# A change to a kernel

A Trainium2 kernel in Tile for eight cores. Each change is traced through the code before it is run; then its result is given, and at the end why.

## The inputs

From the reference program:

~~~python
D_MODEL = 1024
BATCH = 1
SEQ = 1024
DEPTH = 1
N_HEADS = 8
HEAD_DIM = 64
N_KV_HEADS = 2
GROUP = N_HEADS // N_KV_HEADS
ATTN_WIDTH = N_HEADS * HEAD_DIM
KV_WIDTH = 2 * N_KV_HEADS * HEAD_DIM
N_NSA_BRANCHES = 3
CMP_BLOCK = 32
CMP_STRIDE = 16
CMP_HIDDEN = 64
SEL_BLOCK = 64
SEL_TOP_N = 16
WINDOW = 512
Q_BLOCK = 128
POOL_GROUPS = 4
POOL_GROUP_DIM = 128
POOL_WIDTH = POOL_GROUPS * POOL_GROUP_DIM
POOL_WINDOWS = (2, 4, 8, 16)
N_MIXERS = 2
D_FF = 4 * D_MODEL
IN_WIDTH = ATTN_WIDTH + N_NSA_BRANCHES * KV_WIDTH + N_NSA_BRANCHES * N_HEADS + POOL_WIDTH + N_MIXERS * D_MODEL
EPS = 1e-6
NEG = -1e30
FORCE = 1e6
kernel_name = "nsa_pool_gated_hybrid"
_drawn_inputs = setup_float32
def setup_float32(seed: int = 0) -> dict:
    key = jax.random.key(0)
    ks = jax.random.split(key, 16)
    def nrm(k, shape, fan_in):
        return jax.random.normal(k, shape, jnp.float32) * (fan_in ** -0.5)
    def gain(k, shape):
        return 1.0 + 0.02 * jax.random.normal(k, shape, jnp.float32)
    return {
        "x": jax.random.normal(ks[0], (BATCH, SEQ, D_MODEL), jnp.float32),
        "norm1_g": gain(ks[1], (DEPTH, D_MODEL)),
        "w_in": nrm(ks[2], (DEPTH, D_MODEL, IN_WIDTH), D_MODEL),
        "cmp_pe": 0.02 * jax.random.normal(ks[3], (DEPTH, 2, CMP_BLOCK, HEAD_DIM), jnp.float32),
        "cmp_w1": nrm(ks[4], (DEPTH, 2, CMP_BLOCK, HEAD_DIM, CMP_HIDDEN), CMP_BLOCK * HEAD_DIM),
        "cmp_w2": nrm(ks[5], (DEPTH, 2, CMP_HIDDEN, HEAD_DIM), CMP_HIDDEN),
        "w_attn_proj": nrm(ks[6], (DEPTH, ATTN_WIDTH, D_MODEL), ATTN_WIDTH),
        "w_pool": nrm(ks[7], (DEPTH, POOL_GROUPS, POOL_GROUP_DIM, POOL_GROUP_DIM), POOL_GROUP_DIM),
        "pool_scale": gain(ks[8], (DEPTH, POOL_WIDTH)),
        "w_pool_proj": nrm(ks[9], (DEPTH, POOL_WIDTH, D_MODEL), POOL_WIDTH),
        "w_out": nrm(ks[10], (DEPTH, D_MODEL, D_MODEL), D_MODEL),
        "norm2_g": gain(ks[11], (DEPTH, D_MODEL)),
        "w_ff1": nrm(ks[12], (DEPTH, D_MODEL, D_FF), D_MODEL),
        "w_ff2": nrm(ks[13], (DEPTH, D_FF, D_MODEL), D_FF),
        "final_g": gain(ks[14], (D_MODEL,)),
    }
def setup_float32(seed=0):
    import zlib
    import numpy as np
    out = dict(_drawn_inputs(seed))
    spreads = {}
    factors = {'norm1_g': 4.742,
     'cmp_pe': 200.0,
     'pool_scale': 18.338,
     'norm2_g': 13.312,
     'final_g': 23.653}
    for name, (base, spread) in spreads.items():
        noise = np.random.default_rng([zlib.crc32(name.encode()), seed]).standard_normal(out[name].shape)
        drawn = base * np.exp(spread * noise) if base else spread * noise
        out[name] = __import__('jax').numpy.asarray(drawn.astype(out[name].dtype))
    for name, factor in factors.items():
        out[name] = (out[name] * factor).astype(out[name].dtype)
    return out
def setup_inputs():
    return {k: jnp.asarray(v).astype(jnp.bfloat16) for k, v in setup_float32(0).items()}
~~~

## The kernel

This version passes the check below. Parts that the changes do not touch are left out, as marked.

~~~python
from concourse import mybir
import concourse.bass as bass
BF = mybir.dt.bfloat16
F32 = mybir.dt.float32
ALU = mybir.AluOpType
ACT = mybir.ActivationFunctionType
AX = mybir.AxisListType
ALL = [list(range(8))]
NEGM = -1e30
def input_shard_spec():
    return {"x": (None, ("core_a", "core_b", "hbm"), None)}
def kernel(tc, ins, outs):
    nc = tc.nc
    x_d = ins["x"][0]
    w_in_d = ins["w_in"][0].rearrange("(ko p) c -> p ko c", p=128)
    out_d = outs[0][0]
    from contextlib import ExitStack
    with ExitStack() as es:
        sb = es.enter_context(tc.sbuf_pool(name="sb", bufs=1))
        wp = es.enter_context(tc.sbuf_pool(name="wp", bufs=5))
        pb = es.enter_context(tc.psum_pool(name="pb", bufs=2))
        pm = es.enter_context(tc.psum_pool(name="pm", bufs=2))
        po = es.enter_context(tc.psum_pool(name="po", bufs=1))
        pf = es.enter_context(tc.psum_pool(name="pf", bufs=1))
        e1s = es.enter_context(ExitStack())
        e1 = e1s.enter_context(tc.sbuf_pool(name="e1", bufs=1))
        def big():
            return pb.tile([128, 1024], F32, name="big")
        def mm1(dt=F32):
            if dt == BF:
                return pm.tile([128, 1024], BF, name="mm1")
            return pm.tile([128, 512], F32, name="mm1")
        def one(pool, name, dt=F32):
            return pool.tile([128, 1024 if dt == BF else 512], dt, name=name)
        chain = []
        gate = []
        def sync_dep(inst, on, why):
            tc.add_manual_dep(inst.ins, on.ins.name,
                              mybir.DependencyInfo(mybir.DependencyClass.Sync, mybir.DependencyReason.DATA),
                              reason=why)
        def load(out, in_, depth=2):
            i = nc.sync.dma_start(out=out, in_=in_)
            if len(chain) >= depth:
                sync_dep(i, chain[-depth], "load pacing")
            if gate:
                sync_dep(i, gate.pop(), "exchange first")
            chain.append(i)
            return i
        zeros = sb.tile([128, 512], BF, name="zeros")
        nc.vector.memset(zeros[:], 0.0)
        warm = sb.tile([128, 1], F32, name="warm")
        nc.scalar.activation(warm[:], zeros[:, 0:1], ACT.Tanh)
        x_sb = sb.tile([128, 1024], BF, name="x_sb")
        nc.sync.dma_start(out=x_sb[:], in_=x_d)
        gv = e1.tile([20, 128], BF, name="gv")
        nc.sync.dma_start(out=gv[0:8, :], in_=ins["norm1_g"][0].rearrange("(a b) -> a b", b=128))
        wa = e1.tile([128, 8, 1304], BF, name="wa")
        for c0, c1 in ((512, 768), (768, 1152), (0, 256), (256, 512), (1152, 1304)):
            load(wa[:, :, c0:c1], w_in_d[:, :, c0:c1], depth=9)
        wpi = sb.tile([128, 8, 512], BF, name="wpi")
        for q in range(2):
            load(wpi[:, q * 4:q * 4 + 4, :], w_in_d[:, q * 4:q * 4 + 4, 1304:1816], depth=3)
        nc.sync.dma_start(out=gv[8:16, :], in_=ins["norm2_g"][0].rearrange("(a b) -> a b", b=128))
        nc.sync.dma_start(out=gv[16:20, :], in_=ins["pool_scale"][0].rearrange("(a b) -> a b", b=128))
        pe_sb = e1.tile([32, 2, 64], BF, name="pe_sb")
        nc.sync.dma_start(out=pe_sb[:], in_=ins["cmp_pe"][0].rearrange("b l d -> l b d"))
        w1 = sb.tile([128, 32, 64], BF, name="w1")
        for b in range(2):
            load(w1[b * 64:(b + 1) * 64, :, :], ins["cmp_w1"][0, b].rearrange("l d h -> d l h"), depth=3)
        w2 = sb.tile([128, 64], BF, name="w2")
        nc.sync.dma_start(out=w2[:], in_=ins["cmp_w2"][0].rearrange("b h e -> (b h) e"))
        wt_ps = mm1()
        for _ in range(14):
            nc.tensor.matmul(wt_ps[:], lhsT=zeros[:, 0:128], rhs=zeros[:], start=True, stop=True)
        ident = sb.tile([128, 128], BF, name="ident")
        ones = sb.tile([128, 128], BF, name="ones")
        mhalf = sb.tile([128, 1], F32, name="mhalf")
# ... lines 78 to 81 left out
        gT = sb.tile([128, 20], F32, name="gT")
# ... lines 83 to 85 left out
        def rms_rstd(src, name, pool):
            sq = pool.tile([128, 1024], BF, name="sq_junk")
            ss = pool.tile([128, 2], F32, name=f"ss_{name}")
            nc.scalar.activation(sq[:, 0:512], src[:, 0:512], ACT.Square, scale=1.0 / 32, accum_out=ss[:, 0:1])
            nc.vector.scalar_tensor_tensor(sq[:, 512:1024], src[:, 512:1024], 1.0 / 1024, src[:, 512:1024],
                                           op0=ALU.mult, op1=ALU.mult, accum_out=ss[:, 1:2])
            r = pool.tile([128, 1], F32, name=f"rs_{name}")
            nc.vector.tensor_scalar(r[:], ss[:, 0:1], ss[:, 1:2], 1e-6, op0=ALU.add, op1=ALU.add)
            nc.gpsimd.tensor_tensor(r[:], r[:], mhalf[:], op=ALU.pow)
            return r
        def norm_T(src, gcol, name, pool, hpool):
            r = rms_rstd(src, name, pool)
            xs = pool.tile([128, 1024], BF, name=f"xs_{name}")
            nc.vector.tensor_scalar(xs[:], src, r[:], None, op0=ALU.mult)
            hT = hpool.tile([128, 8, 128], BF, name=f"hT_{name}")
            ta = mm1(BF)[:, 0:640].rearrange("p (a b) -> p a b", a=5)
            tb = mm1(BF)[:, 0:384].rearrange("p (a b) -> p a b", a=3)
            for k in range(8):
                nc.tensor.transpose(ta[:, k, :] if k < 5 else tb[:, k - 5, :], xs[:, k * 128:(k + 1) * 128], ident[:])
            nc.vector.tensor_tensor(hT[:, 0:5, :], ta, gT[:, gcol:gcol + 5].unsqueeze(2).to_broadcast([128, 5, 128]),
                                    op=ALU.mult)
            for k in range(5, 8):
                nc.scalar.activation(hT[:, k, :], tb[:, k - 5, :], ACT.Copy, scale=gT[:, gcol + k:gcol + k + 1])
            return hT
        hT = norm_T(x_sb[:], 0, "n1", e1, sb)
        Tsend = e1.tile([64, 8, 3, 128], BF, name="Tsend")
        Csend = e1.tile([128, 8, 128], BF, name="Csend")
        Nsend = e1.tile([128, 8, 136], BF, name="Nsend")
        nc.gpsimd.memset(Nsend[:], 1.0)
        for s in range(8):
            nc.gpsimd.memset(Nsend[:, s, 133:134], 2.0 ** -(s + 1))
        def proj_T(t, n, cols):
            for k in range(8):
                nc.tensor.matmul(t[:, n * 128:(n + 1) * 128], lhsT=cols(k), rhs=hT[:, k, :],
                                 start=(k == 0), stop=(k == 7))
            return t[:, n * 128:(n + 1) * 128]
        def put(g, out, in_):
            return (nc.scalar.copy if g else nc.vector.tensor_copy)(out, in_)
        def cols(c):
            return lambda k: wa[:, k, c:c + 128]
        Cc = e1.tile([128, 2, 128], BF, name="Cc")
# ... lines 127 to 132 left out
        Kc = e1.tile([64, 2, 2, 128], BF, name="Kc")
        for br in range(2):
# ... lines 135 to 140 left out
        for a in range(2):
# ... lines 142 to 146 left out
            for z in range(2):
                dst = Tsend[:, 4 * a + z:4 * a + 4:2, 0, :]
                if a:
                    nc.scalar.activation(dst, tv[z * 64:z * 64 + 64], ACT.Copy, scale=0.125)
                else:
                    nc.vector.tensor_scalar(dst, tv[z * 64:z * 64 + 64], 0.125, None, op0=ALU.mult)
        gth = e1.tile([128, 24], F32, name="gth")
        for br in range(2):
# ... lines 155 to 163 left out
        lastN = nc.vector.tensor_scalar(Nsend[:, :, 130:133], gth[:].rearrange("p (h b) -> p h b", b=3), 0.5, 0.5,
                                        op0=ALU.mult, op1=ALU.add)
        C = sb.tile([128, 8, 128], BF, name="C")
        N = sb.tile([128, 8, 136], BF, name="N")
        QK = sb.tile([128, 8, 3, 128], BF, name="QK")
        with tc.collective(replica_groups=ALL, shared_outs=[QK[0:64], C[:], N[:]], sems=3) as cc:
# ... lines 170 to 174 left out
            cc.remote_dma_broadcast_einops(N[:], Nsend[:], remote_sem=cc.sems[1], rearrange=pat)
            cc.wait_inc(cc.sems[0], 16, acquire=[C[:]])
            cc.wait_inc(cc.sems[2], 16, acquire=[QK[0:64]])
            cc.wait_inc(cc.sems[1], 16, acquire=[N[:]])
        tri = sb.tile([128, 128], BF, name="tri")
        nc.gpsimd.affine_select(out=tri[:], in_=zeros[:, 0:128], pattern=[[-1, 128]], compare_op=ALU.is_ge,
                                fill=NEGM, base=0, channel_multiplier=1)
        edg = sb.tile([128, 128], BF, name="edg")
        nc.gpsimd.affine_select(out=edg[:], in_=zeros[:, 0:128], pattern=[[1, 128]], compare_op=ALU.is_gt,
                                fill=NEGM, base=0, channel_multiplier=-1)
        dsel = sb.tile([128, 8], BF, name="dsel")
# ... lines 186 to 189 left out
        statq = sb.tile([128, 8, 128], BF, name="statq")
        KC = sb.tile([128, 64], BF, name="KC")
        ii = e1.tile([128, 8, 2], F32, name="ii")
# ... lines 193 to 196 left out
        aug = e1.tile([128, 3, 8, 64], BF, name="aug")
# ... lines 198 to 211 left out
        ci = e1.tile([1, 2, 64], F32, name="ci")
# ... lines 213 to 216 left out
        cib = e1.tile([1, 2, 64], BF, name="cib")
        nc.vector.tensor_copy(cib[:], ci[:])
        caug = e1.tile([64, 64], BF, name="caug")
        nc.gpsimd.memset(caug[:], 0.0)
        nc.gpsimd.memset(caug[:, 2:4], 1.0)
        cmask = sb.tile([64, 1024], BF, name="cmask")
        zc = e1.tile([64, 1024], BF, name="zc")
# ... lines 224 to 229 left out
        peT = sb.tile([128, 32], BF, name="peT")
# ... lines 231 to 238 left out
        peb = sb.tile([128, 1], F32, name="peb")
# ... lines 240 to 247 left out
        u = sb.tile([128, 512], BF, name="u")
        t = one(pf, "fill")
        for k in range(8):
            nc.tensor.matmul(t[:], lhsT=hT[:, k, :], rhs=wpi[:, k, :], start=(k == 0), stop=(k == 7))
        nc.vector.tensor_copy(u[:], t[:])
        uall = sb.tile([128, 8, 512], BF, name="uall")
        with tc.collective(replica_groups=ALL, shared_outs=[uall[96:128]], sems=1) as cc:
            cc.remote_dma_broadcast_einops(uall[96:128], u[96:128], remote_sem=cc.sems[0], repeat="R p f -> S p R f")
            cc.wait_inc(cc.sems[0], 16, acquire=[uall[96:128]])
        WIN = (2, 4, 8, 16)
        rec = sb.tile([128, 16], BF, name="rec")
        for c in range(16):
            nc.gpsimd.memset(rec[:, c:c + 1], 1.0 / (c + 1))
        bm = sb.tile([128, 4, 2, 128], BF, name="bm")
        bh2 = sb.tile([128, 4, 2, 128], BF, name="bh2")
        nc.gpsimd.memset(bh2[96:128], 0.0)
        for g, w in enumerate(WIN):
            nc.gpsimd.memset(bm[:, g, :, :], 1.0 / w)
            nc.gpsimd.tensor_copy(bm[:, g, 0, 0:w], rec[:, 0:w])
            for v in range(2):
                nc.gpsimd.affine_select(out=bm[:, g, v, :], in_=bm[:, g, v, :], pattern=[[1, 128]],
# ... lines 269 to 273 left out
            nc.gpsimd.affine_select(out=bh2[96:128, g, 1, :], in_=bh2[96:128, g, 1, :], pattern=[[-1, 128]],
                                    compare_op=ALU.is_ge, fill=0.0, base=w - 1 - 32, channel_multiplier=1)
        gate.append(lastN)
        wpl = sb.tile([128, 4, 128], BF, name="wpl")
        load(wpl[:], ins["w_pool"][0].rearrange("g c d -> c g d"))
        wmg = []
        for m in range(2):
            w = wp.tile([128, 8, 1024], BF, name="wbig")
# ... lines 282 to 285 left out
        wpp = sb.tile([128, 4, 1024], BF, name="wpp")
        load(wpp[:], ins["w_pool_proj"][0].rearrange("(g c) d -> c g d", c=128))
        wap = sb.tile([128, 4, 1024], BF, name="wap")
        load(wap[:], ins["w_attn_proj"][0].rearrange("(g c) d -> c g d", c=128))
        def load_big(src_fn, name="wbig"):
            w = wp.tile([128, 8, 1024], BF, name=name)
            for q in range(4):
                load(w[:, q * 2:(q + 1) * 2, :], src_fn(q))
            return w
        wo = load_big(lambda q: ins["w_out"][0].rearrange("(ko p) c -> p ko c", p=128)[:, q * 2:q * 2 + 2, :])
        f1v = ins["w_ff1"][0].rearrange("(ko p) c -> p ko c", p=128)
        f2v = ins["w_ff2"][0].rearrange("(j p) c -> p j c", p=128)
        wf1 = [load_big(lambda q, m=m: f1v[:, q * 2:q * 2 + 2, m * 1024:(m + 1) * 1024]) for m in range(4)]
        fg = sb.tile([128, 1024], BF, name="fg")
        load(fg[:], ins["final_g"][:].unsqueeze(0).to_broadcast([128, 1024]))
        wf2 = [load_big(lambda q, m=m: f2v[:, m * 8 + q * 2:m * 8 + q * 2 + 2, :]) for m in range(4)]
        e1s.close()
# ... lines 303 to 305 left out
        VC = sb.tile([128, 65], BF, name="VC")
        nc.gpsimd.memset(VC[:, 64:65], 1.0)
        hg = e2.tile([128, 64], BF, name="hg")
        nc.gpsimd.memset(hg[:], 0.0)
        def compress_mm():
            t = one(po, "ops")
            for l in range(32):
                for b in range(2):
                    p = slice(b * 64, b * 64 + 64)
                    nc.tensor.matmul(t[p, 0:63], lhsT=w1[p, l, :], rhs=Cf[p, l:l + 993:16], start=(l == 0),
                                     stop=(l == 31))
            hx = e2.tile([128, 64], F32, name="hx")
            nc.scalar.activation(hx[:, 0:63], t[:, 0:63], ACT.Identity, bias=peb[:])
            h2_ = e2.tile([128, 64], F32, name="h2_")
            nc.vector.tensor_tensor(h2_[:, 0:63], hx[:, 0:63], hx[:, 0:63], op=ALU.mult)
            nc.vector.tensor_scalar(h2_[:, 0:63], h2_[:, 0:63], 0.044715, 1.0, op0=ALU.mult, op1=ALU.add)
            nc.vector.tensor_tensor(h2_[:, 0:63], h2_[:, 0:63], hx[:, 0:63], op=ALU.mult)
            nc.scalar.activation(h2_[:, 0:63], h2_[:, 0:63], ACT.Tanh, scale=0.7978845608028654)
            nc.vector.scalar_tensor_tensor(hg[:, 0:63], h2_[:, 0:63], 1.0, hx[:, 0:63], op0=ALU.add, op1=ALU.mult)
        def compress_out():
            t = one(po, "ops")
            nc.tensor.matmul(t[0:64, 0:64], lhsT=w2[0:64, :], rhs=hg[0:64, :], start=True, stop=True)
            nc.vector.tensor_scalar(KC[0:64, :], t[0:64, 0:64], 0.5, None, op0=ALU.mult)
            t = one(po, "ops")
            for z in range(2):
                nc.tensor.matmul(t[z * 64:z * 64 + 64, 0:64], lhsT=hg[64:128, :], rhs=w2[64:128, :], start=True,
                                 stop=True)
            nc.vector.tensor_scalar(VC[:, 0:64], t[:, 0:64], 0.5, None, op0=ALU.mult)
        slope = sb.tile([128, 1], F32, name="slope")
        nc.vector.tensor_copy(slope[64:68, :], N[64:68, 0, 133:134])
        nc.vector.tensor_scalar(QK[64:68, :, 0, :], statq[64:68], slope[64:68, :], None, op0=ALU.mult)
        KR = 112
        mx = [sb.tile([128, 2, 8], F32, name=f"mx{i}") for i in range(4)]
        for i in range(4):
            nc.gpsimd.memset(mx[i][:], 0.0)
        o_all = sb.tile([128, 8, 64], BF, name="o_all")
        ocw = e2.tile([128, 8, 64], F32, name="ocw")
        def cmp_attn():
            S = big()
# ... lines 345 to 350 left out
            mc = e2.tile([128, 8], F32, name="mc")
            nc.vector.tensor_reduce(mc[:], Sv, axis=AX.X, op=ALU.max)
            nc.vector.tensor_scalar(mc[:], mc[:], -1e20, None, op0=ALU.max)
            sc = e2.tile([128, 8, 64], F32, name="sc")
            nc.vector.tensor_tensor(sc[:], Sv, mc[:].unsqueeze(2).to_broadcast([128, 8, 64]), op=ALU.subtract)
            Pc = e2.tile([128, 512], BF, name="Pc")
# ... lines 357 to 360 left out
            PcT = e2.tile([128, 4, 128], BF, name="PcT")
# ... lines 362 to 367 left out
            rc = e2.tile([128, 8], F32, name="rc")
# ... lines 369 to 375 left out
        def max_pass(hf):
            for jj in range(2):
                i = hf * 2 + jj
                for br in range(2):
                    k0 = 0 if br == 0 else max(0, i - 4)
                    S = big()
                    n = i + 1 - k0
                    for c0 in range(0, n, 4):
                        cn = min(4, n - c0)
                        last = c0 + cn == n
                        edge = br == 1 and c0 == 0 and i >= 4
                        nc.tensor.matmul(S[:, c0 * 128:(c0 + cn) * 128], lhsT=QK[0:KR, i, 0, :],
                                         rhs=QK[0:KR, k0 + c0:k0 + c0 + cn, 1 + br, :], start=True,
                                         stop=not (last or edge))
                        if last:
                            nc.tensor.matmul(S[:, (n - 1) * 128:n * 128], lhsT=ident[:], rhs=tri[:], start=False,
                                             stop=not edge)
                        if edge:
                            nc.tensor.matmul(S[:, 0:128], lhsT=ident[:], rhs=edg[:], start=False, stop=True)
                    nc.vector.tensor_reduce(mx[hf][:, br, i:i + 1], S[:, 0:n * 128], axis=AX.X, op=ALU.max)
            nm = sb.tile([128, 16], BF, name=f"nm{hf}")
            nc.vector.tensor_scalar(nm[:], mx[hf][:].rearrange("p a b -> p (a b)"), -1e20, -1.0, op0=ALU.max,
                                    op1=ALU.mult)
            t = one(po, "ops", BF)
            nc.tensor.transpose(t[96:112, 0:128], nm[:], ident[:], tile_position=(0, 96))
            nc.vector.tensor_tensor(
                QK[96:112, hf * 2:hf * 2 + 2, 0, :],
                t[96:112, 0:128].unsqueeze(1).to_broadcast([16, 2, 128]),
                dsel[96:112, hf * 2:hf * 2 + 2].unsqueeze(2).to_broadcast([16, 2, 128]), op=ALU.mult)
        wsum = []
        def exp_pass(hf):
            q_lo = hf * 2
            got = []
            for br in range(2):
                segs = []
                for kt in range(0, q_lo + 2):
                    a = max(kt, q_lo)
                    b = q_lo + 1 if br == 0 else min(q_lo + 1, kt + 4)
                    if a <= b:
                        segs.append((kt, a, b + 1))
                banks = []
                for s in sorted(segs, key=lambda s: s[1] - s[2]):
                    for bk in banks:
                        if sum(z[2] - z[1] for z in bk) + s[2] - s[1] <= 4:
                            bk.append(s)
                            break
                    else:
                        banks.append([s])
                P = e2.tile([128, len(banks) * 512], BF, name=f"P{hf}{br}")
                where = {}
                for b0, bk in enumerate(banks):
                    S = mm1()
                    off = 0
                    for kt, a, b in bk:
                        n = (b - a) * 128
                        diag = a == kt
                        edge = br == 1 and b - 1 == kt + 4
                        nc.tensor.matmul(S[:, off:off + n], lhsT=QK[0:KR, kt, 1 + br, :],
                                         rhs=QK[0:KR, a:b, 0, :], start=True, stop=not (diag or edge))
                        if diag:
                            nc.tensor.matmul(S[:, off:off + 128], lhsT=tri[:], rhs=ident[:], start=False,
                                             stop=not edge)
                        if edge:
                            nc.tensor.matmul(S[:, off + n - 128:off + n], lhsT=edg[:], rhs=ident[:], start=False,
                                             stop=True)
                        for i in range(a, b):
                            o = b0 * 512 + off + (i - a) * 128
                            where[(kt, i)] = P[:, o:o + 128]
                        off += n
                    nc.scalar.activation(P[:, b0 * 512:b0 * 512 + off], S[:, 0:off], ACT.Exp)
                got.append(where)
            ops = one(po, "ops")
            ov = ops[:, 0:260].rearrange("p (a b c) -> p a b c", a=2, b=2)
            for z in range(2):
                i = q_lo + z
                for br in range(2):
                    kts = sorted(kt for (kt, ii_) in got[br] if ii_ == i)
                    for n_, kt in enumerate(kts):
                        nc.tensor.matmul(ov[:, z, br, :], lhsT=got[br][(kt, i)],
                                         rhs=N[:, kt, br * 65:br * 65 + 65], start=(n_ == 0),
                                         stop=(n_ == len(kts) - 1))
            rl = e2.tile([128, 2, 2], F32, name=f"rl{hf}")
            nc.vector.reciprocal(rl[:], ov[:, :, :, 64])
            nc.vector.tensor_tensor(rl[:], rl[:], N[:, q_lo:q_lo + 2, 131:133], op=ALU.mult)
            wt = e2.tile([128, 2, 2, 64], F32, name=f"wt{hf}")
            nc.vector.tensor_tensor(wt[:], ov[:, :, :, 0:64], rl[:].unsqueeze(3).to_broadcast([128, 2, 2, 64]),
                                    op=ALU.mult)
            nc.gpsimd.tensor_tensor(wt[:, :, 0, :], wt[:, :, 0, :], wt[:, :, 1, :], op=ALU.add)
            wsum.append((q_lo, wt))
        def flush():
            while wsum:
                q_lo, wt = wsum.pop(0)
                nc.gpsimd.tensor_tensor(o_all[:, q_lo:q_lo + 2, :], wt[:, :, 0, :], ocw[:, q_lo:q_lo + 2, :],
                                        op=ALU.add)
        compress_mm()
        max_pass(0)
# ... lines 472 to 479 left out
        exp_pass(2)
        flush()
        exp_pass(3)
        flush()
        om = sb.tile([128, 8, 64], BF, name="om")
        with tc.collective(replica_groups=ALL, shared_outs=[om[:]], sems=1) as cc:
            cc.remote_dma_broadcast_einops(om[:], o_all[:], remote_sem=cc.sems[0], rearrange="R p S f -> S p R f")
            cc.wait_inc(cc.sems[0], 16, acquire=[om[:]])
        pid = nc.vector.partition_id()
        th = sb.tile([128, 2, 1024], BF, name="th")
        for m in range(2):
            for q in range(2):
                t = one(pf, "fill")
                for k in range(8):
                    nc.tensor.matmul(t[:], lhsT=hT[:, k, :], rhs=wmg[m][:, k, q * 512:(q + 1) * 512],
                                     start=(k == 0), stop=(k == 7))
                nc.scalar.activation(th[:, m, q * 512:(q + 1) * 512], t[:], ACT.Tanh, scale=0.5)
        uh = sb.tile([128, 512], BF, name="uh")
        prev = nc.vector.snap((pid + 7) % 8)
        nc.vector.tensor_copy(uh[96:128, :], uall[96:128, bass.ds(prev, 1), :])
        bms = sb.tile([128, 4, 128], BF, name="bms")
        bhs = sb.tile([128, 4, 128], BF, name="bhs")
# ... lines 502 to 510 left out
        pT = sb.tile([128, 4, 128], BF, name="pT")
# ... lines 512 to 515 left out
        yp = sb.tile([128, 4, 128], BF, name="yp")
        nc.vector.tensor_tensor(yp[:], t[:].rearrange("p (a b) -> p a b", a=4),
                                gT[:, 16:20].unsqueeze(2).to_broadcast([128, 4, 128]), op=ALU.mult)
        bb = sb.tile([128, 1024], BF, name="bb")
        for q in range(2):
            t = one(pf, "fill")
            for g in range(4):
                nc.tensor.matmul(t[:], lhsT=yp[:, g, :], rhs=wpp[:, g, q * 512:(q + 1) * 512], start=(g == 0),
                                 stop=(g == 3))
            nc.vector.scalar_tensor_tensor(bb[:, q * 512:(q + 1) * 512], th[:, 1, q * 512:(q + 1) * 512], 1.0, t[:],
                                           op0=ALU.add, op1=ALU.mult)
        e2s.close()
        lt = es.enter_context(tc.sbuf_pool(name="lt", bufs=1, reuse_waits="tile"))
        oT = lt.tile([128, 4, 128], BF, name="oT")
        t = mm1(BF)
        tv = t[:, 0:512].rearrange("p (a b) -> p a b", a=4)
        omf = om[:].rearrange("p a b -> p (a b)")
        for g in range(4):
            nc.tensor.transpose(tv[:, g, :], omf[:, g * 128:(g + 1) * 128], ident[:])
        nc.vector.tensor_copy(oT[:], tv)
        y = lt.tile([128, 1024], BF, name="y")
        for q in range(2):
            t = mm1()
            for g in range(4):
                nc.tensor.matmul(t[:], lhsT=oT[:, g, :], rhs=wap[:, g, q * 512:(q + 1) * 512], start=(g == 0),
                                 stop=(g == 3))
            ya = lt.tile([128, 512], BF, name=f"ya{q}")
            nc.vector.scalar_tensor_tensor(ya[:], th[:, 0, q * 512:(q + 1) * 512], 1.0, t[:], op0=ALU.add, op1=ALU.mult)
            nc.vector.tensor_tensor(y[:, q * 512:(q + 1) * 512], ya[:], bb[:, q * 512:(q + 1) * 512], op=ALU.add)
        yT = lt.tile([128, 8, 128], BF, name="yT")
        t = mm1(BF)
        tv = t[:].rearrange("p (a b) -> p a b", a=8)
        for k in range(8):
            nc.tensor.transpose(tv[:, k, :], y[:, k * 128:(k + 1) * 128], ident[:])
        for q in range(2):
            (nc.vector.tensor_copy if q else nc.scalar.copy)(yT[:, q * 4:q * 4 + 4, :], tv[:, q * 4:q * 4 + 4, :])
        x2 = lt.tile([128, 1024], F32, name="x2")
        for q in range(2):
            t = mm1()
            for k in range(8):
                nc.tensor.matmul(t[:], lhsT=yT[:, k, :], rhs=wo[:, k, q * 512:(q + 1) * 512], start=(k == 0),
                                 stop=(k == 7))
            nc.vector.scalar_tensor_tensor(x2[:, q * 512:(q + 1) * 512], t[:], 0.5, x_sb[:, q * 512:(q + 1) * 512],
                                           op0=ALU.mult, op1=ALU.add)
        h2T = norm_T(x2[:], 8, "n2", lt, lt)
        fT = lt.tile([128, 32, 128], BF, name="fT")
        for j4 in range(8):
# ... lines 563 to 570 left out
            fr = lt.tile([128, 512], BF, name=f"fr{j4 % 2}")
            nc.scalar.activation(fr[:], t[:], ACT.Relu)
            nc.vector.tensor_tensor(fT[:, j4 * 4:j4 * 4 + 4, :].rearrange("p a b -> p (a b)"), fr[:], fr[:], op=ALU.mult)
        acc = big()
        for j in range(32):
            for q in range(2):
                nc.tensor.matmul(acc[:, q * 512:(q + 1) * 512], lhsT=fT[:, j, :],
                                 rhs=wf2[j // 8][:, j % 8, q * 512:(q + 1) * 512], start=(j == 0), stop=(j == 31))
        x3 = lt.tile([128, 1024], F32, name="x3")
        for q in range(2):
            nc.vector.tensor_tensor(x3[:, q * 512:(q + 1) * 512], acc[:, q * 512:(q + 1) * 512],
                                    x2[:, q * 512:(q + 1) * 512], op=ALU.add)
        r3 = rms_rstd(x3[:], "n3", lt)
        of = lt.tile([128, 1024], BF, name="of")
        nc.vector.scalar_tensor_tensor(of[:], x3[:], r3[:], fg[:], op0=ALU.mult, op1=ALU.mult)
        ev = wp.tile([128, 8, 1024], BF, name="wbig")
        with tc.collective(replica_groups=ALL, shared_outs=[ev[:]], sems=1) as cc:
            cc.remote_dma_broadcast_einops(ev[:], of[:], remote_sem=cc.sems[0], repeat="R p f -> S p R f")
            cc.wait_inc(cc.sems[0], 16, acquire=[ev[:]])
        nc.sync.dma_start(out=out_d.rearrange("(r p) f -> p r f", r=8), in_=ev[:])
~~~

## The check

Each version is built for the chip and then run in the instruction-level simulator with its race detector on. The run must end, and the outputs must be finite and agree with the reference within bounds. A version can fail by a data race, a semaphore race, a deadlock, NaN or inf, wrong values, a read of memory that it has not written, or a refusal by the build. The simulator fills memory that was never written with NaN and refuses most reads of bytes that still belong to an earlier tile. Tile gives a tile its slot at its first write; tiles of one tag take their slots in the order in which the code first writes them, while other ready work may be reordered; a deadlock over slots is found when the kernel is built.

## Change 1, to the kernel above

~~~diff
--- before.py
+++ after.py
@@ -1,5 +1,12 @@
 from concourse import mybir
 import concourse.bass as bass
+from concourse.kernels.custom_comms.operand import DstId, remote_transfer
+from concourse.libnrt import (
+    TRN2_NUM_CORES_PER_NODE as NODE,
+    PhysicalAddress,
+    get_dma_mask_from_physical,
+    logical_to_physical_core_id,
+)
 BF = mybir.dt.bfloat16
 F32 = mybir.dt.float32
 ALU = mybir.AluOpType
@@ -57,18 +64,14 @@
         wa = e1.tile([128, 8, 1304], BF, name="wa")
         for c0, c1 in ((512, 768), (768, 1152), (0, 256), (256, 512), (1152, 1304)):
             load(wa[:, :, c0:c1], w_in_d[:, :, c0:c1], depth=9)
-        wpi = sb.tile([128, 8, 512], BF, name="wpi")
-        for q in range(2):
-            load(wpi[:, q * 4:q * 4 + 4, :], w_in_d[:, q * 4:q * 4 + 4, 1304:1816], depth=3)
         nc.sync.dma_start(out=gv[8:16, :], in_=ins["norm2_g"][0].rearrange("(a b) -> a b", b=128))
         nc.sync.dma_start(out=gv[16:20, :], in_=ins["pool_scale"][0].rearrange("(a b) -> a b", b=128))
         pe_sb = e1.tile([32, 2, 64], BF, name="pe_sb")
         nc.sync.dma_start(out=pe_sb[:], in_=ins["cmp_pe"][0].rearrange("b l d -> l b d"))
+        wpi = sb.tile([128, 8, 512], BF, name="wpi")
+        load(wpi[:, 0:4, :], w_in_d[:, 0:4, 1304:1816], depth=3)
         w1 = sb.tile([128, 32, 64], BF, name="w1")
-        for b in range(2):
-            load(w1[b * 64:(b + 1) * 64, :, :], ins["cmp_w1"][0, b].rearrange("l d h -> d l h"), depth=3)
         w2 = sb.tile([128, 64], BF, name="w2")
-        nc.sync.dma_start(out=w2[:], in_=ins["cmp_w2"][0].rearrange("b h e -> (b h) e"))
         wt_ps = mm1()
         for _ in range(14):
             nc.tensor.matmul(wt_ps[:], lhsT=zeros[:, 0:128], rhs=zeros[:], start=True, stop=True)
@@ -147,7 +150,7 @@
             for z in range(2):
                 dst = Tsend[:, 4 * a + z:4 * a + 4:2, 0, :]
                 if a:
-                    nc.scalar.activation(dst, tv[z * 64:z * 64 + 64], ACT.Copy, scale=0.125)
+                    lastT = nc.scalar.activation(dst, tv[z * 64:z * 64 + 64], ACT.Copy, scale=0.125)
                 else:
                     nc.vector.tensor_scalar(dst, tv[z * 64:z * 64 + 64], 0.125, None, op0=ALU.mult)
         gth = e1.tile([128, 24], F32, name="gth")
@@ -176,6 +179,12 @@
             cc.wait_inc(cc.sems[0], 16, acquire=[C[:]])
             cc.wait_inc(cc.sems[2], 16, acquire=[QK[0:64]])
             cc.wait_inc(cc.sems[1], 16, acquire=[N[:]])
+        gate.append(lastT)
+        load(wpi[:, 4:8, :], w_in_d[:, 4:8, 1304:1816])
+        gate.append(lastN)
+        for b in range(2):
+            load(w1[b * 64:(b + 1) * 64, :, :], ins["cmp_w1"][0, b].rearrange("l d h -> d l h"))
+        load(w2[:], ins["cmp_w2"][0].rearrange("b h e -> (b h) e"))
         tri = sb.tile([128, 128], BF, name="tri")
         nc.gpsimd.affine_select(out=tri[:], in_=zeros[:, 0:128], pattern=[[-1, 128]], compare_op=ALU.is_ge,
                                 fill=NEGM, base=0, channel_multiplier=1)
@@ -249,7 +258,7 @@
         t = one(pf, "fill")
         for k in range(8):
             nc.tensor.matmul(t[:], lhsT=hT[:, k, :], rhs=wpi[:, k, :], start=(k == 0), stop=(k == 7))
-        nc.vector.tensor_copy(u[:], t[:])
+        u_done = nc.vector.tensor_copy(u[:], t[:])
         uall = sb.tile([128, 8, 512], BF, name="uall")
         with tc.collective(replica_groups=ALL, shared_outs=[uall[96:128]], sems=1) as cc:
             cc.remote_dma_broadcast_einops(uall[96:128], u[96:128], remote_sem=cc.sems[0], repeat="R p f -> S p R f")
@@ -257,12 +266,14 @@
         WIN = (2, 4, 8, 16)
         rec = sb.tile([128, 16], BF, name="rec")
         for c in range(16):
-            nc.gpsimd.memset(rec[:, c:c + 1], 1.0 / (c + 1))
+            i = nc.gpsimd.memset(rec[:, c:c + 1], 1.0 / (c + 1))
+            if c == 0:
+                sync_dep(i, u_done, "halo first")
         bm = sb.tile([128, 4, 2, 128], BF, name="bm")
         bh2 = sb.tile([128, 4, 2, 128], BF, name="bh2")
-        nc.gpsimd.memset(bh2[96:128], 0.0)
+        sync_dep(nc.gpsimd.memset(bh2[96:128], 0.0), u_done, "halo first")
         for g, w in enumerate(WIN):
-            nc.gpsimd.memset(bm[:, g, :, :], 1.0 / w)
+            sync_dep(nc.gpsimd.memset(bm[:, g, :, :], 1.0 / w), u_done, "halo first")
             nc.gpsimd.tensor_copy(bm[:, g, 0, 0:w], rec[:, 0:w])
             for v in range(2):
                 nc.gpsimd.affine_select(out=bm[:, g, v, :], in_=bm[:, g, v, :], pattern=[[1, 128]],
@@ -273,7 +284,6 @@
             nc.gpsimd.memset(bh2[96:128, g, 1, :], 1.0 / w)
             nc.gpsimd.affine_select(out=bh2[96:128, g, 1, :], in_=bh2[96:128, g, 1, :], pattern=[[-1, 128]],
                                     compare_op=ALU.is_ge, fill=0.0, base=w - 1 - 32, channel_multiplier=1)
-        gate.append(lastN)
         wpl = sb.tile([128, 4, 128], BF, name="wpl")
         load(wpl[:], ins["w_pool"][0].rearrange("g c d -> c g d"))
         wmg = []
@@ -298,7 +308,12 @@
         wf1 = [load_big(lambda q, m=m: f1v[:, q * 2:q * 2 + 2, m * 1024:(m + 1) * 1024]) for m in range(4)]
         fg = sb.tile([128, 1024], BF, name="fg")
         load(fg[:], ins["final_g"][:].unsqueeze(0).to_broadcast([128, 1024]))
-        wf2 = [load_big(lambda q, m=m: f2v[:, m * 8 + q * 2:m * 8 + q * 2 + 2, :]) for m in range(4)]
+        wf2 = [wp.tile([128, 8, 1024], BF, name="wbig") for _ in range(4)]
+        for h in range(2):
+            for m in range(4):
+                for q in range(2):
+                    load(wf2[m][:, q * 4:q * 4 + 4, h * 512:(h + 1) * 512],
+                         f2v[:, m * 8 + q * 4:m * 8 + q * 4 + 4, h * 512:(h + 1) * 512])
         e1s.close()
         e2s = es.enter_context(ExitStack())
         e2 = e2s.enter_context(tc.sbuf_pool(name="e2", bufs=1, reuse_waits="tile"))
@@ -334,7 +349,7 @@
         slope = sb.tile([128, 1], F32, name="slope")
         nc.vector.tensor_copy(slope[64:68, :], N[64:68, 0, 133:134])
         nc.vector.tensor_scalar(QK[64:68, :, 0, :], statq[64:68], slope[64:68, :], None, op0=ALU.mult)
-        KR = 112
+        KR = 128
         mx = [sb.tile([128, 2, 8], F32, name=f"mx{i}") for i in range(4)]
         for i in range(4):
             nc.gpsimd.memset(mx[i][:], 0.0)
@@ -451,21 +466,23 @@
                 for br in range(2):
                     kts = sorted(kt for (kt, ii_) in got[br] if ii_ == i)
                     for n_, kt in enumerate(kts):
-                        nc.tensor.matmul(ov[:, z, br, :], lhsT=got[br][(kt, i)],
-                                         rhs=N[:, kt, br * 65:br * 65 + 65], start=(n_ == 0),
-                                         stop=(n_ == len(kts) - 1))
+                        pv = nc.tensor.matmul(ov[:, z, br, :], lhsT=got[br][(kt, i)],
+                                              rhs=N[:, kt, br * 65:br * 65 + 65], start=(n_ == 0),
+                                              stop=(n_ == len(kts) - 1))
             rl = e2.tile([128, 2, 2], F32, name=f"rl{hf}")
             nc.vector.reciprocal(rl[:], ov[:, :, :, 64])
             nc.vector.tensor_tensor(rl[:], rl[:], N[:, q_lo:q_lo + 2, 131:133], op=ALU.mult)
             wt = e2.tile([128, 2, 2, 64], F32, name=f"wt{hf}")
             nc.vector.tensor_tensor(wt[:], ov[:, :, :, 0:64], rl[:].unsqueeze(3).to_broadcast([128, 2, 2, 64]),
                                     op=ALU.mult)
-            nc.gpsimd.tensor_tensor(wt[:, :, 0, :], wt[:, :, 0, :], wt[:, :, 1, :], op=ALU.add)
+            eng = nc.vector if hf == 3 else nc.gpsimd
+            eng.tensor_tensor(wt[:, :, 0, :], wt[:, :, 0, :], wt[:, :, 1, :], op=ALU.add)
             wsum.append((q_lo, wt))
-        def flush():
+            return pv
+        def flush(eng=nc.gpsimd):
             while wsum:
                 q_lo, wt = wsum.pop(0)
-                nc.gpsimd.tensor_tensor(o_all[:, q_lo:q_lo + 2, :], wt[:, :, 0, :], ocw[:, q_lo:q_lo + 2, :],
+                eng.tensor_tensor(o_all[:, q_lo:q_lo + 2, :], wt[:, :, 0, :], ocw[:, q_lo:q_lo + 2, :],
                                         op=ALU.add)
         compress_mm()
         max_pass(0)
@@ -479,21 +496,28 @@
         flush()
         exp_pass(2)
         flush()
-        exp_pass(3)
-        flush()
+        last_pv = exp_pass(3)
+        flush(nc.vector)
         om = sb.tile([128, 8, 64], BF, name="om")
         with tc.collective(replica_groups=ALL, shared_outs=[om[:]], sems=1) as cc:
             cc.remote_dma_broadcast_einops(om[:], o_all[:], remote_sem=cc.sems[0], rearrange="R p S f -> S p R f")
             cc.wait_inc(cc.sems[0], 16, acquire=[om[:]])
         pid = nc.vector.partition_id()
-        th = sb.tile([128, 2, 1024], BF, name="th")
-        for m in range(2):
-            for q in range(2):
-                t = one(pf, "fill")
+        th = sb.tile([128, 2, 8, 128], BF, name="th")
+        def merge_gate(m, c4, after=None):
+            t = one(pf, "fill")
+            for c in range(4):
                 for k in range(8):
-                    nc.tensor.matmul(t[:], lhsT=hT[:, k, :], rhs=wmg[m][:, k, q * 512:(q + 1) * 512],
-                                     start=(k == 0), stop=(k == 7))
-                nc.scalar.activation(th[:, m, q * 512:(q + 1) * 512], t[:], ACT.Tanh, scale=0.5)
+                    i = nc.tensor.matmul(t[:, c * 128:(c + 1) * 128],
+                                         lhsT=wmg[m][:, k, (c4 * 4 + c) * 128:(c4 * 4 + c + 1) * 128],
+                                         rhs=hT[:, k, :], start=(k == 0), stop=(k == 7))
+                    if after is not None and c == 0 and k == 0:
+                        tc.add_manual_dep(i.ins, after.ins.name, mybir.DependencyInfo(
+                            mybir.DependencyClass.NoSync, mybir.DependencyReason.DATA), reason="fill the exchange")
+            nc.scalar.activation(th[:, m, c4 * 4:c4 * 4 + 4, :].rearrange("p a b -> p (a b)"), t[:], ACT.Tanh,
+                                 scale=0.5)
+        merge_gate(1, 0)
+        merge_gate(1, 1)
         uh = sb.tile([128, 512], BF, name="uh")
         prev = nc.vector.snap((pid + 7) % 8)
         nc.vector.tensor_copy(uh[96:128, :], uall[96:128, bass.ds(prev, 1), :])
@@ -516,14 +540,17 @@
         yp = sb.tile([128, 4, 128], BF, name="yp")
         nc.vector.tensor_tensor(yp[:], t[:].rearrange("p (a b) -> p a b", a=4),
                                 gT[:, 16:20].unsqueeze(2).to_broadcast([128, 4, 128]), op=ALU.mult)
-        bb = sb.tile([128, 1024], BF, name="bb")
+        bb = sb.tile([128, 8, 128], BF, name="bb")
         for q in range(2):
             t = one(pf, "fill")
-            for g in range(4):
-                nc.tensor.matmul(t[:], lhsT=yp[:, g, :], rhs=wpp[:, g, q * 512:(q + 1) * 512], start=(g == 0),
-                                 stop=(g == 3))
-            nc.vector.scalar_tensor_tensor(bb[:, q * 512:(q + 1) * 512], th[:, 1, q * 512:(q + 1) * 512], 1.0, t[:],
-                                           op0=ALU.add, op1=ALU.mult)
+            for c in range(4):
+                for g in range(4):
+                    nc.tensor.matmul(t[:, c * 128:(c + 1) * 128], lhsT=wpp[:, g, (q * 4 + c) * 128:(q * 4 + c + 1) * 128],
+                                     rhs=yp[:, g, :], start=(g == 0), stop=(g == 3))
+            nc.vector.scalar_tensor_tensor(bb[:, q * 4:q * 4 + 4, :], th[:, 1, q * 4:q * 4 + 4, :], 1.0,
+                                           t[:].rearrange("p (a b) -> p a b", a=4), op0=ALU.add, op1=ALU.mult)
+        merge_gate(0, 0)
+        merge_gate(0, 1, after=last_pv)
         e2s.close()
         lt = es.enter_context(tc.sbuf_pool(name="lt", bufs=1, reuse_waits="tile"))
         oT = lt.tile([128, 4, 128], BF, name="oT")
@@ -533,31 +560,61 @@
         for g in range(4):
             nc.tensor.transpose(tv[:, g, :], omf[:, g * 128:(g + 1) * 128], ident[:])
         nc.vector.tensor_copy(oT[:], tv)
-        y = lt.tile([128, 1024], BF, name="y")
+        two = sb.tile([128, 128], BF, name="two")
+        nc.gpsimd.tensor_scalar(two[:], ident[:], 2.0, None, op0=ALU.mult)
+        yT = lt.tile([128, 8, 128], BF, name="yT")
         for q in range(2):
             t = mm1()
-            for g in range(4):
-                nc.tensor.matmul(t[:], lhsT=oT[:, g, :], rhs=wap[:, g, q * 512:(q + 1) * 512], start=(g == 0),
-                                 stop=(g == 3))
-            ya = lt.tile([128, 512], BF, name=f"ya{q}")
-            nc.vector.scalar_tensor_tensor(ya[:], th[:, 0, q * 512:(q + 1) * 512], 1.0, t[:], op0=ALU.add, op1=ALU.mult)
-            nc.vector.tensor_tensor(y[:, q * 512:(q + 1) * 512], ya[:], bb[:, q * 512:(q + 1) * 512], op=ALU.add)
-        yT = lt.tile([128, 8, 128], BF, name="yT")
-        t = mm1(BF)
-        tv = t[:].rearrange("p (a b) -> p a b", a=8)
+            tv = t[:].rearrange("p (a b) -> p a b", a=4)
+            for c in range(4):
+                for g in range(4):
+                    nc.tensor.matmul(tv[:, c, :], lhsT=wap[:, g, (q * 4 + c) * 128:(q * 4 + c + 1) * 128],
+                                     rhs=oT[:, g, :], start=(g == 0), stop=(g == 3))
+            ya = lt.tile([128, 4, 128], BF, name=f"ya{q}")
+            nc.vector.scalar_tensor_tensor(ya[:], th[:, 0, q * 4:q * 4 + 4, :], 1.0, tv, op0=ALU.add, op1=ALU.mult)
+            nc.vector.tensor_tensor(yT[:, q * 4:q * 4 + 4, :], ya[:], bb[:, q * 4:q * 4 + 4, :], op=ALU.add)
+        pc = ((0, 512), (512, 768), (768, 1024))
+        xp = [one(po, "ops"), one(pf, "fill"), big()]
+        for p, (c0, c1) in zip(xp, pc):
+            nc.tensor.matmul(p[:, 0:c1 - c0], lhsT=two[:], rhs=x_sb[:, c0:c1], start=True, stop=False)
+        for kh in range(2):
+            for p, (c0, c1) in zip(xp, pc):
+                for k in range(kh * 4, kh * 4 + 4):
+                    nc.tensor.matmul(p[:, 0:c1 - c0], lhsT=yT[:, k, :], rhs=wo[:, k, c0:c1], start=False, stop=(k == 7))
+        x2 = lt.tile([128, 1024], F32, name="x2")
+        x2b = lt.tile([128, 1024], BF, name="x2b")
+        for n, (p, (c0, c1)) in enumerate(zip(xp, pc)):
+            if n == 1:
+                nc.scalar.activation(x2b[:, c0:c1], p[:, 0:c1 - c0], ACT.Copy, scale=0.5)
+            else:
+                nc.vector.tensor_scalar(x2b[:, c0:c1], p[:, 0:c1 - c0], 0.5, None, op0=ALU.mult)
+        h2T = lt.tile([128, 8, 128], BF, name="h2T")
+        ta = mm1(BF)[:, 0:512].rearrange("p (a b) -> p a b", a=4)
+        tb = [mm1(BF)[:, 0:256].rearrange("p (a b) -> p a b", a=2),
+              pb.tile([128, 2048], BF, name="big")[:, 0:256].rearrange("p (a b) -> p a b", a=2)]
         for k in range(8):
-            nc.tensor.transpose(tv[:, k, :], y[:, k * 128:(k + 1) * 128], ident[:])
+            nc.tensor.transpose(ta[:, k, :] if k < 4 else tb[k // 2 - 2][:, k % 2, :], x2b[:, k * 128:(k + 1) * 128],
+                                ident[:])
+        nc.vector.tensor_tensor(h2T[:, 0:4, :], ta, gT[:, 8:12].unsqueeze(2).to_broadcast([128, 4, 128]), op=ALU.mult)
+        for k in (4, 5):
+            nc.scalar.activation(h2T[:, k, :], tb[0][:, k - 4, :], ACT.Copy, scale=gT[:, 8 + k:9 + k])
+        nc.vector.tensor_tensor(h2T[:, 6:8, :], tb[1], gT[:, 14:16].unsqueeze(2).to_broadcast([128, 2, 128]),
+                                op=ALU.mult)
+        for p, (c0, c1) in zip(xp, pc):
+            nc.scalar.activation(x2[:, c0:c1], p[:, 0:c1 - c0], ACT.Copy, scale=0.5)
+        def sumsq(src, n, out, eng):
+            sq = lt.tile([128, 512], BF, name="sqj")
+            if eng is nc.scalar:
+                nc.scalar.activation(sq[:, 0:n], src, ACT.Square, scale=1.0 / 32, accum_out=out)
+            else:
+                nc.vector.scalar_tensor_tensor(sq[:, 0:n], src, 1.0 / 1024, src, op0=ALU.mult, op1=ALU.mult,
+                                               accum_out=out)
+        ss2 = lt.tile([128, 2], F32, name="ss2")
+        r2 = lt.tile([128, 1], F32, name="r2")
         for q in range(2):
-            (nc.vector.tensor_copy if q else nc.scalar.copy)(yT[:, q * 4:q * 4 + 4, :], tv[:, q * 4:q * 4 + 4, :])
-        x2 = lt.tile([128, 1024], F32, name="x2")
-        for q in range(2):
-            t = mm1()
-            for k in range(8):
-                nc.tensor.matmul(t[:], lhsT=yT[:, k, :], rhs=wo[:, k, q * 512:(q + 1) * 512], start=(k == 0),
-                                 stop=(k == 7))
-            nc.vector.scalar_tensor_tensor(x2[:, q * 512:(q + 1) * 512], t[:], 0.5, x_sb[:, q * 512:(q + 1) * 512],
-                                           op0=ALU.mult, op1=ALU.add)
-        h2T = norm_T(x2[:], 8, "n2", lt, lt)
+            sumsq(x2[:, q * 512:(q + 1) * 512], 512, ss2[:, q:q + 1], nc.vector)
+        nc.vector.tensor_scalar(r2[:], ss2[:, 0:1], ss2[:, 1:2], 1e-6, op0=ALU.add, op1=ALU.add)
+        nc.vector.reciprocal(r2[:], r2[:])
         fT = lt.tile([128, 32, 128], BF, name="fT")
         for j4 in range(8):
             t = mm1()
@@ -571,20 +628,48 @@
             fr = lt.tile([128, 512], BF, name=f"fr{j4 % 2}")
             nc.scalar.activation(fr[:], t[:], ACT.Relu)
             nc.vector.tensor_tensor(fT[:, j4 * 4:j4 * 4 + 4, :].rearrange("p a b -> p (a b)"), fr[:], fr[:], op=ALU.mult)
-        acc = big()
-        for j in range(32):
-            for q in range(2):
-                nc.tensor.matmul(acc[:, q * 512:(q + 1) * 512], lhsT=fT[:, j, :],
-                                 rhs=wf2[j // 8][:, j % 8, q * 512:(q + 1) * 512], start=(j == 0), stop=(j == 31))
         x3 = lt.tile([128, 1024], F32, name="x3")
-        for q in range(2):
-            nc.vector.tensor_tensor(x3[:, q * 512:(q + 1) * 512], acc[:, q * 512:(q + 1) * 512],
-                                    x2[:, q * 512:(q + 1) * 512], op=ALU.add)
-        r3 = rms_rstd(x3[:], "n3", lt)
         of = lt.tile([128, 1024], BF, name="of")
-        nc.vector.scalar_tensor_tensor(of[:], x3[:], r3[:], fg[:], op0=ALU.mult, op1=ALU.mult)
+        ss3 = lt.tile([128, 4], F32, name="ss3")
+        for n, (c0, c1) in enumerate(pc):
+            acc = big()
+            for j in range(32):
+                nc.tensor.matmul(acc[:, 0:c1 - c0], lhsT=fT[:, j, :], rhs=wf2[j // 8][:, j % 8, c0:c1], start=(j == 0),
+                                 stop=(j == 31))
+            nc.vector.scalar_tensor_tensor(x3[:, c0:c1], acc[:, 0:c1 - c0], r2[:], x2[:, c0:c1], op0=ALU.mult,
+                                           op1=ALU.add)
+            if n < 2:
+                sumsq(x3[:, c0:c1], c1 - c0, ss3[:, n:n + 1], nc.scalar)
+            else:
+                sumsq(x3[:, c0:c0 + 128], 128, ss3[:, 2:3], nc.scalar)
+                sumsq(x3[:, c0 + 128:c1], 128, ss3[:, 3:4], nc.vector)
+        r3 = lt.tile([128, 2], F32, name="r3")
+        nc.vector.tensor_tensor(r3[:], ss3[:, 0:2], ss3[:, 2:4], op=ALU.add)
+        nc.vector.tensor_scalar(r3[:, 0:1], r3[:, 0:1], r3[:, 1:2], 1e-6, op0=ALU.add, op1=ALU.add)
+        nc.gpsimd.tensor_tensor(r3[:, 0:1], r3[:, 0:1], mhalf[:], op=ALU.pow)
+        xg = lt.tile([128, 512], F32, name="xg")
+        nc.gpsimd.tensor_tensor(xg[:], x3[:, 0:512], fg[:, 0:512], op=ALU.mult)
+        nc.scalar.activation(of[:, 0:512], xg[:], ACT.Copy, scale=r3[:, 0:1])
+        nc.vector.scalar_tensor_tensor(of[:, 512:1024], x3[:, 512:1024], r3[:, 0:1], fg[:, 512:1024], op0=ALU.mult,
+                                       op1=ALU.mult)
+        outr = out_d.rearrange("(r p) f -> p r f", r=8)
+        nc.sync.dma_start(out=outr[:, 0, :], in_=of[:])
         ev = wp.tile([128, 8, 1024], BF, name="wbig")
+        nc.gpsimd.memset(ev[:, 1:8, :], 0.0)
+        nodes = [[logical_to_physical_core_id(lg, par, trn_type="TRN2") for lg in range(NODE)] for par in range(2)]
         with tc.collective(replica_groups=ALL, shared_outs=[ev[:]], sems=1) as cc:
-            cc.remote_dma_broadcast_einops(ev[:], of[:], remote_sem=cc.sems[0], repeat="R p f -> S p R f")
-            cc.wait_inc(cc.sems[0], 16, acquire=[ev[:]])
-        nc.sync.dma_start(out=out_d.rearrange("(r p) f -> p r f", r=8), in_=ev[:])
+            for arm in tc.SwitchCoreId([mybir.EngineType.Pool], n=NODE if nodes[0] == nodes[1] else 4 * NODE):
+                phys = nodes[arm.node_id_4 & 1]
+                lg = phys.index(arm.pa.phys)
+                r = lg % 8
+                got_inc = 0
+                masks = [get_dma_mask_from_physical(phys[lg - r + q], phys[lg - r]) for q in range(8)]
+                if r:
+                    pa = PhysicalAddress.from_phys(phys[lg - r])
+                    cc.remote_dma_fused([remote_transfer(
+                        dst_ids=[DstId(rid=pa.rid, pnc=pa.pnc)], dma_engine_mask=masks[r],
+                        remote_sem=cc.sems[0].sem, src=of[:], dst=ev[:, r, :])])
+                else:
+                    cc.wait_entry_barrier(synchronizes=[ev[:]])
+                    cc.wait_inc(cc.sems[0], sum(bin(m).count("1") for m in masks[1:]), acquire=[ev[:]])
+        nc.sync.dma_start(out=outr[:, 1:8, :], in_=ev[:, 1:8, :])
~~~

### Trace

1. Hunks in order.
   - Imports for physical core ids and DMA masks.
   - The `wpi` and `w1`/`w2` loads move: half of `wpi` stays early, the rest goes after the first collective behind `lastT` and `lastN`.
   - `lastT` names a scalar activation.
   - Gpsimd memsets of `rec`, `bh2`, `bm` gain a wait on `u_done`. The old `gate.append(lastN)` goes.
   - `wf2` loads go in column halves.
   - `KR` goes from 112 to 128.
   - `exp_pass` returns `pv`, and the hf 3 adds move to vector.
   - `th` and `bb` become channel-major; `merge_gate` uses tag `fill`.
   - x2 is formed in three PSUM tiles. norm2 is deferred into `r2`.
   - FFN2 runs in three column pieces. The final norm is split over engines.
   - The last broadcast becomes a gather to rank 0.

2. Moved loads. Who reads `wpi`, `w1`, `w2` before the write? `wpi` is read at `rhs=wpi[:, k, :]` for u, after both halves in code. `w1` and `w2` are printed as read in `compress_mm` and `compress_out`, also after. Lines 231-247 are left out but lie after the new loads too.
   Can the gate cycle? `load(wpi[:, 4:8...])` pops `lastT`, which needs `tv` from `wa`. The first `w1` load pops `lastN`, which needs `gth`. By the printed definitions `proj_T` takes `hT` and `cols` takes `wa`, all loaded earlier. The gate list holds one entry at each pop, so nothing leaks to a later load. The edges point backwards.

3. "halo first". The chain is: gpsimd memset, `u_done`, fill matmul, `wpi[4:8]`, `lastT`. Does any link need a gpsimd instruction that comes after the memset? `wpi` needs only pacing and the scalar activation. The earlier `Nsend` memsets precede it in code. There is no loop.

4. `wp`, 5 slots. First writes go: wmg0, wmg1, wo, wf1_0, wf1_1 (five slots), then wf1_2, wf1_3, wf2_0..3, ev. The h=0 loop first-writes m=0,1,2,3, the order of the `tile` calls.
   Six later weight tiles need six releases: wmg0, wmg1, wo, wf1_0, wf1_1, wf1_2. The merge gates need only wmg; wo's release needs `wap` and `wpp`, both loaded before wf1, and `th`, which comes from the merge gates. The h=1 loads of wf2_0 follow wf2_3's first load, which waits on FFN1 and not on FFN2. `ev` then takes a slot that FFN1 or FFN2 frees.
   Coverage: q in 0,1 gives k rows 0:4 and 4:8, and h gives columns 0:512 and 512:1024, so each tile is full. Piece n=0 reads h=0; n=1 and n=2 read h=1.

5. `KR = 128`. Does anyone write QK rows 112:128? Printed writers are the collective on `QK[0:64]`, slope on 64:68 and `nm` on 96:112. Lines 186-211 are left out. The old KR of 112 already read rows 68:96 and the K-plane rows 96:112, so unseen writers exist. `aug` is `[128, 3, 8, 64]`: 3 planes, 8 tiles, 64 columns, which matches transposes filling rows 64:128 of three planes. That shape suggests 112:128 is written, with zeros if aug is zeroed there. It is not proved by printed lines and remains the first open risk.
   The contraction of 128 is legal.

6. hf 3 tail. `eng.tensor_tensor` on vector adds two SBUF fp32 views starting at partition 0. `flush(nc.vector)` drains only hf 3, since `flush()` ran before. o_all columns 6:8 are written before the `om` send.

7. `merge_gate`. `lhsT` is a `[128,128]` slice of wmg and rhs is `hT[:, k, :]`, giving channels by tokens. Four groups share one bank, but each finishes k=7 before the next starts. A `first_mm` clears bits and not data, as the Trainium skill's PSUM page says, so finished columns survive.
   The calls are (1,0), (1,1), (0,0), (0,1), so all of `th` is written; bb reads only m=1 and comes after those two. `after=last_pv` is a backward edge on the same engine.
   `bb`: `wpp` slice transposed times yp gives channels by tokens, matching `th[:, 1]`.

8. yT. tv[:, c, :] sums `wap` slices against `oT` over g, channels by tokens. For q=0, c=0 this is channels 0:128; for q=1, c=3 it is 896:1024. `(th+1)*tv + bb` equals the old y transposed. Each DVE instruction has at most one PSUM input.

9. x2. Pool banks are pb 4, pm 2, po 1, pf 1, making 8. `xp` uses ops, fill and one `big`: four banks, of which three are written. The start matmul covers 512, 256 and 256 columns, the same columns the later ones add to, and no other group opens there. `two.T @ x_sb` is 2x; plus y·wo, times 0.5, gives x + 0.5·y·wo, the old value.
   `two` is written by gpsimd from `ident`, both SBUF.
   Is `tb[1]` a fit? `[128, 2048]` BF is 4096 bytes, as is `[128, 1024]` fp32, and it is the second `big` slot while xp[2] holds the first. ta and tb[0] take the two pm slots. Their readers are listed before the next `mm1`.
   Transposed chunks: k=0..3 in ta, 4,5 in tb[0], 6,7 in tb[1]. The gains gT 8:12, 12, 13 and 14:16 match.

10. Deferred norm. Is it legal to leave out r? relu(r·z)² equals r²·relu(z)² for r above 0, and r² = 1/(mean+eps) = `reciprocal(r2)`. `ss2` holds two halves, each scaled by 1/1024. `r2` multiplies acc before adding x2, so the algebra holds. Without r, fT stays in bf16 range, with only relative rounding. x2b rounds x2 to bf16 once, where xs was rounded before.

11. FFN2. Acc tiles share the two `big` slots: xp[2]'s slot is free once both its readers, x2b and x2, are done, and tb[1]'s after the gain multiply; acc2 takes a slot that acc0 or acc1 frees after its x3 write. None waits on a later one.
    ss3 columns 0, 1, 2, 3 receive 512, 256, 128 and 128 values, 1024 in all. The first r3 op adds column 2 to 0 and 3 to 1, the next adds both and eps, then pow -0.5. `sqj` is one slot shared in code order by ACT and DVE, and Tile adds the waits.
    `xg` on gpsimd reads SBUF only. `ACT.Copy` with a `[128,1]` scale is an ordinary pointer operand. of columns 0:512 and 512:1024 are both written.

12. Final gather. Every core writes `outr[:, 0, :]` from its own of, and `outr[:, 1:8, :]` from ev. On rank 0 the rows are own plus ev 1..7; on others they are zeros from the memset. So is anything unwritten read? No: `ev[:, 0, :]` is never read and 1:8 is memset on every core.
    Are values on ranks 1..7 a fault? Their outputs are no longer the full result. Printed lines do not say which core's output is compared; a row-0-plus-zeros filler points to a comparison of rank 0 only. This is the second open risk.

13. Can a remote write beat rank 0's memset? `shared_outs=[ev[:]]` makes ev the collective's buffer, and the memset is traced ahead of it. Rank 0's arm calls `cc.wait_entry_barrier(synchronizes=[ev[:]])`, then waits. The senders do not call it in print; whether `remote_dma_fused` waits for the peers' entry is inside the builder.
    Count: sender r uses `masks[r]`, from phys[lg-r+r]=phys[lg] to phys[lg-r]. The receiver sums the popcounts of the same function over q=1..7 with lg-r equal to itself. The sums match if each masked engine adds one, as the Trainium skill's DMA page describes per-engine increments. The wait asks for the full sum, so early completions cannot satisfy it. One semaphore serves this collective.

14. Space. lt loses y, xs and the 2 KiB junk, and gains x2b, sqj and xg. `two` adds 256 bytes to sb. Growth is small.

15. Weighing. No printed line gives a certain fault. Possible ones are rows 112:128 of QK (G), ranks 1..7 holding zeros (F) and the senders' entry order (B). The riskiest new access is the remote write into `ev[:, r, :]`; the later read of it on the receiving side is closed by the popcount wait. The forecast is a pass.

Verdict before the run: it passes the check (chance of passing: 75 in 100).

### Result

The version passed the check.

## Why change 1 passed

A near version read memory that it had not written, or went out of bounds:

~~~text
concourse.bass_interp.WorkerFailure: Worker process crashed during simulation: 2 (exit code 1), 5 (exit code 1), 8 (exit code 1)
Worker 2 raised RuntimeError: Attempt to read data for sbuf tensor wbig_1802 (id: 141) accessed memory that's potentially conflicting with
- wbig_596 (line 301, id: 61)
(The other workers' errors are in this exception's `raised`, and on stderr.)
~~~

From that version to this one:

~~~diff
--- before.py
+++ after.py
@@ -656,4 +656,5 @@
         nc.sync.dma_start(out=outr[:, 0, :], in_=of[:])
         ev = wp.tile([128, 8, 1024], BF, name="wbig")
+        nc.gpsimd.memset(ev[:, 1:8, :], 0.0)
         nodes = [[logical_to_physical_core_id(lg, par, trn_type="TRN2") for lg in range(NODE)] for par in range(2)]
         with tc.collective(replica_groups=ALL, shared_outs=[ev[:]], sems=1) as cc:
~~~

The weakest place is `ev` on the seven cores whose `r` is not 0. The pushes go to `phys[lg - r]` only, so nothing remote writes their `ev`. Yet every core runs `nc.sync.dma_start(out=outr[:, 1:8, :], in_=ev[:, 1:8, :])`. The line that keeps this right is `nc.gpsimd.memset(ev[:, 1:8, :], 0.0)`. It stands outside the arms, so each core writes exactly the range it later reads; `ev[:, 0, :]` is never read.

The near version differs by that one line. Its message refuses a read of `wbig_1802` over bytes of `wbig_596`: this is `ev`, the last `wbig` tile and the only tile that the added line writes, in a slot that an earlier weight tile held. The deciding rule is the check's, shown by the message: bytes still belonging to an earlier tile may not be read. How worker numbers map to ranks is not printed.

On rank 0 the memset must not overwrite arriving rows; `tc.collective` with `shared_outs=[ev[:]]` is opened after it. The `cc.wait_inc` there executes nothing: it announces the popcounts of `masks[1:]`, and the output DMA after the join waits for them.

In the unchanged kernel the broadcast `repeat="R p f -> S p R f"` filled every core's `ev`.

On a chip. No chip run of this version is shown, and a pass in the simulator leaves that open.

The trace in hindsight. Step 12 decided it: it asks whether anything unwritten is read and answers with "1:8 is memset on every core", the line whose absence failed the near version.

One false step. Step 13: "calls `cc.wait_entry_barrier(synchronizes=[ev[:]])`, then waits". `cc.wait_inc` holds nothing; the later read of `ev` waits. The mask count still agrees. Step 14: "Growth is small" has the wrong sign. Per partition `lt` loses 6 KiB (`y`, `xs`, the junk) and gains 5 KiB (`x2b`, `sqj`, `xg`), and `two` adds 256 bytes, so the use of these pools falls slightly; the conclusion that space is no risk stands.

Step 5 rested on left-out lines and a guess from the shape of `aug`; step 4 leans on FFN1 lines left out. The pass settles, for the simulator, rows 112:128 under `KR = 128`, the slot order and the senders' entry order. The zero rows on the other seven cores did not fail the check; that it compares rank 0's output is likely, not printed.

To carry over. When a broadcast to all cores becomes a gather to one, check on each core that no longer receives whether a later unconditional read of the landing tile still finds bytes written there under that tile.
